# A change to a kernel

A Trainium2 kernel in Tile. Each change is traced through the code before it is run; then its result is given, and at the end why.

## The inputs

From the reference program:

~~~python
D_MODEL = 1024
BATCH = 1
SEQ = 1024
DEPTH = 1
CHUNK = 64
MIX_WIDTH = D_MODEL
ATT_WIDTH = MIX_WIDTH // 2
GMLP_WIDTH = MIX_WIDTH - ATT_WIDTH
ATT_HEAD_DIM = 64
ATT_VDIM = 2 * ATT_HEAD_DIM
ATT_HEADS = ATT_WIDTH // ATT_VDIM
Q_BLOCK = 128
GMLP_BLOCK = 128
GMLP_GROUPS = 4
GMLP_GROUP_DIM = GMLP_WIDTH // GMLP_GROUPS
IN_WIDTH = 3 * ATT_WIDTH + 2 * GMLP_WIDTH
PEER_HEADS = 8
PEER_KEYS = 128
PEER_EXPERTS = PEER_KEYS * PEER_KEYS
PEER_TOPK = 16
PEER_QDIM = 256
PEER_HALF = PEER_QDIM // 2
PEER_TOKEN_BLOCK = 128
EPS = 1e-6
kernel_name = 'hybrid_diffattn_gmlp_peer_block'
_drawn_inputs = setup_inputs
def setup_inputs(seed: int = 0) -> dict:
    key = jax.random.key(seed)
    ks = jax.random.split(key, 20)
    f32 = jnp.float32
    nrm = lambda k, shp, sc: jax.random.normal(k, shp, f32) * sc
    return {
        'x': nrm(ks[0], (BATCH, SEQ, D_MODEL), 1.0),
        'w_in': nrm(ks[1], (DEPTH, D_MODEL, IN_WIDTH), D_MODEL ** -0.5),
        'lam_q1': nrm(ks[2], (DEPTH, ATT_HEAD_DIM), 0.1),
        'lam_k1': nrm(ks[3], (DEPTH, ATT_HEAD_DIM), 0.1),
        'lam_q2': nrm(ks[4], (DEPTH, ATT_HEAD_DIM), 0.1),
        'lam_k2': nrm(ks[5], (DEPTH, ATT_HEAD_DIM), 0.1),
        'g_subln': 1.0 + nrm(ks[6], (DEPTH, ATT_VDIM), 0.02),
        'w_s': nrm(ks[7], (DEPTH, GMLP_GROUPS, GMLP_BLOCK, GMLP_BLOCK), GMLP_BLOCK ** -0.5),
        'b_s': 1.0 + nrm(ks[8], (DEPTH, GMLP_GROUPS, GMLP_BLOCK), 0.02),
        'g_gv': 1.0 + nrm(ks[9], (DEPTH, GMLP_WIDTH), 0.02),
        'g_gout': 1.0 + nrm(ks[10], (DEPTH, GMLP_WIDTH), 0.02),
        'w_out': nrm(ks[11], (DEPTH, MIX_WIDTH, D_MODEL), MIX_WIDTH ** -0.5),
        'g_mix': 1.0 + nrm(ks[12], (DEPTH, D_MODEL), 0.02),
        'g_ffn': 1.0 + nrm(ks[13], (DEPTH, D_MODEL), 0.02),
        'peer_wq': nrm(ks[14], (DEPTH, D_MODEL, PEER_HEADS * PEER_QDIM), D_MODEL ** -0.5),
        'peer_keys': nrm(ks[15], (DEPTH, PEER_HEADS, 2, PEER_KEYS, PEER_HALF), PEER_HALF ** -0.5),
        'peer_wu': nrm(ks[16], (DEPTH, PEER_EXPERTS, D_MODEL), D_MODEL ** -0.5),
        'peer_wv': nrm(ks[17], (DEPTH, PEER_EXPERTS, D_MODEL), PEER_HEADS ** -0.5),
        'g_final': 1.0 + nrm(ks[18], (D_MODEL,), 0.02),
    }
def setup_inputs(seed=0):
    import zlib
    import numpy as np
    out = dict(_drawn_inputs(seed))
    spreads = {}
    factors = {'g_subln': 10.582,
     'b_s': 26.703,
     'g_gv': 21.018,
     'g_gout': 8.636,
     'g_ffn': 8.732,
     'g_final': 8.42}
    for name, (base, spread) in spreads.items():
        noise = np.random.default_rng([zlib.crc32(name.encode()), seed]).standard_normal(out[name].shape)
        drawn = base * np.exp(spread * noise) if base else spread * noise
        out[name] = __import__('jax').numpy.asarray(drawn.astype(out[name].dtype))
    for name, factor in factors.items():
        out[name] = (out[name] * factor).astype(out[name].dtype)
    return out
~~~

## The kernel

This version passes the check below. Parts that the changes do not touch are left out, as marked.

~~~python
import concourse.bass as bass
import concourse.tile as tile
from concourse import mybir
from concourse.masks import make_identity
F32 = mybir.dt.float32
F32R = mybir.dt.float32r
BF16 = mybir.dt.bfloat16
I32 = mybir.dt.int32
U32 = mybir.dt.uint32
AF = mybir.ActivationFunctionType
ALU = mybir.AluOpType
AX = mybir.AxisListType
PSUM = bass.MemoryType.PSUM
DRAM = bass.MemoryType.DRAM
P = 128
D = 1024
NT = 1024
NB = NT // P
DC = D // P
HD = 64
NH = 4
PH = 8
K = 16
EPS = 1e-6
SLOPES = [2.0 ** (-8.0 * (h + 1) / NH) for h in range(NH)]
# ... lines 26 to 31 stand in the diff
    from contextlib import ExitStack
    with ExitStack() as ctx:
        E = ctx.enter_context
# ... lines 35 to 89 stand in the diff
            t = sm.tile([P, 8], F32, name=name + "_t", tag="rs_t")[:, :n]
            dve.tensor_scalar(v, ms, inv, EPS, ALU.mult, ALU.add)
            dve.tensor_scalar(t.bitcast(I32), v.bitcast(I32), 1, None, ALU.logical_shift_right)
            dve.tensor_scalar(y.bitcast(I32), t.bitcast(I32), -1, 0x5F3759DF, ALU.mult, ALU.add)
            for _ in range(3):
                dve.scalar_tensor_tensor(t, y, -0.5, y, op0=ALU.mult, op1=ALU.mult)
                dve.tensor_tensor(t, t, v, ALU.mult)
                dve.scalar_tensor_tensor(y, t, 1.5, y, op0=ALU.add, op1=ALU.mult)
# ... lines 98 to 152 stand in the diff
                    jk = f1.tile([P, D], BF16, name=f"jk_{b}", tag="oh")
# ... lines 154 to 160 stand in the diff
                    for dc in range(DC):
# ... lines 162 to 170 stand in the diff
                            if c == 0:
                                for h in range(NH):
                                    hs = slice(h * P, (h + 1) * P)
                                    dve.tensor_scalar(t[:, hs], ps[b][:, hs], rs[b], HD ** -0.5 / SLOPES[h], ALU.mult, ALU.mult)
                                qT[b] = f4.tile([P, NH, P], F32, name=f"qT{b}", tag="qT")
# ... lines 176 to 186 stand in the diff
                            u[b] = f4.tile([P, 512], F32, name=f"u{b}", tag="u")
                            act.activation(u[b], ps[b], AF.Gelu_apprx_tanh, scale=rs[b])
# ... lines 189 to 196 stand in the diff
                    sq = f1.tile([P, 512], F32, name=f"sq{b}", tag="sq")
                    sq3 = sq.rearrange("p (a b) -> p a b", a=4)
                    m4 = sm.tile([P, 4], F32, name=f"m4{b}", tag="m4")
                    dve.tensor_tensor(sq, gv, gv, ALU.mult)
                    dve.tensor_reduce(m4, sq3, axis=AX.X, op=ALU.add)
                    r4 = rsqrt(m4, 4, 1.0 / P, f"rg{b}")
                    dve.tensor_tensor(gv3, gv3, r4.unsqueeze(2).to_broadcast([P, 4, P]), ALU.mult)
                    dve.tensor_tensor(gv, gv, ggv_r, ALU.mult)
                    pg = smp.tile([P, 512], F32, name=f"pg{b}", tag="smp")
                    y = mix[:, 512:1024]
                    for g in range(4):
                        pe.matmul(pg[:, g * P:(g + 1) * P], wsT[:, g, :], gv[:, g * P:(g + 1) * P], start=True, stop=True)
                    for g in range(4):
                        gs = slice(g * P, (g + 1) * P)
                        dve.scalar_tensor_tensor(y[:, gs], pg[:, gs], bsT[:, g:g + 1], u[b][:, gs], op0=ALU.add, op1=ALU.mult)
                    y3 = y.rearrange("p (a b) -> p a b", a=4)
                    dve.tensor_tensor(sq, y, y, ALU.mult)
                    m4b = sm.tile([P, 4], F32, name=f"m4b{b}", tag="m4")
                    dve.tensor_reduce(m4b, sq3, axis=AX.X, op=ALU.add)
                    r4b = rsqrt(m4b, 4, 1.0 / P, f"ry{b}")
# ... lines 217 to 242 stand in the diff
                            for j in range(kn):
                                pe.transpose(pt[:, j * P:(j + 1) * P], pm[0][:, (k0 + j) * P:(k0 + j + 1) * P], ident)
                            aT = f2.tile([P, 512], F32, name=f"aT{b}_{h}_{k0}", tag="qk")
                            act.activation(aT[:, :kn * P], pt[:, :kn * P], AF.Copy)
                            for j in range(kn):
                                pe.matmul(o_ps[:, h * P:(h + 1) * P], aT[:, j * P:(j + 1) * P],
# ... lines 249 to 262 stand in the diff
                    for fc in range(DC):
# ... lines 264 to 272 stand in the diff
                        sp.dma_start(t, d["x"][b * P:(b + 1) * P, cs])
# ... lines 274 to 281 stand in the diff
                    for hf in range(2):
                        act.activation(xs[:, hf * 512:(hf + 1) * 512], x1[b, hf], AF.Square, accum_out=ms2[:, hf:hf + 1])
                    dve.tensor_tensor(ms, ms2[:, 0:1], ms2[:, 1:2], ALU.add)
                    rs2_t[b] = sel.tile([P, 1], F32, name=f"rs2_{b}", tag="rs2")
# ... lines 286 to 296 stand in the diff
                        kt = f2.tile([P, 4, P], F32, name=f"kt{c}", tag="qk")
                        sp.dma_start(kt, d["keys"][:, c * 4:(c + 1) * 4, :])
                        wk_r = {}
                        for dq in range(DC // 2):
                            wq = wp.tile([P, 4, 256], F32, name=f"wq{c}_{dq}", tag="wraw")
                            sp.dma_start(wq, d["w_q"][:, c * 4:(c + 1) * 4, dq * 256:(dq + 1) * 256])
                            wr = wp.tile([P, 2, 512], F32, name=f"wk{c}_{dq}", tag="wraw")
                            for j in range(2):
                                pk = smp.tile([P, 512], F32, name=f"pk{c}_{dq}_{j}", tag="smp")
                                for q in range(4):
                                    pe.matmul(pk[:, q * P:(q + 1) * P], wq[:, q, j * P:(j + 1) * P], kt[:, q, :],
                                              start=True, stop=True)
                                act.activation(wr[:, j, :], pk, AF.Copy)
                            sp.dma_start(wk_d[c][dq], wr)
# ... lines 311 to 327 stand in the diff
                            s_ = ps[b][:, q * P:(q + 1) * P]
                            v_, i_ = vals[b][:, h, hf, :], idxs[b][:, h, hf, :]
                            rep = sm.tile([P, P], F32, name=f"rep{b}_{c}_{q}", tag="rep")
                            dve.max(v_[:, 0:8], s_)
                            dve.max_index(i_[:, 0:8], v_[:, 0:8], s_)
                            dve.match_replace(rep, v_[:, 0:8], s_, -3e38)
                            dve.max(v_[:, 8:16], rep)
                            dve.max_index(i_[:, 8:16], v_[:, 8:16], rep)
# ... lines 336 to 342 stand in the diff
            cand = f1.tile([P, PH, 64], F32, name=f"cand{b}", tag="cand")
            dve.tensor_tensor(cand[:, :, 0:16], v1[:, :, 0:1].to_broadcast([P, PH, 16]), v2, ALU.add)
            for (i0, i1, j1, o) in ((1, 4, 8, 16), (4, 8, 4, 40)):
                ni = i1 - i0
                dve.tensor_tensor(cand[:, :, o:o + ni * j1].rearrange("p h (i j) -> p h i j", i=ni),
                                  v1[:, :, i0:i1].unsqueeze(3).to_broadcast([P, PH, ni, j1]),
                                  v2[:, :, 0:j1].unsqueeze(2).to_broadcast([P, PH, ni, j1]), ALU.add)
            dve.tensor_tensor(cand[:, :, 56:64], v1[:, :, 8:16], v2[:, :, 0:1].to_broadcast([P, PH, 8]), ALU.add)
            best = f1.tile([P, PH, K], F32, name=f"best{b}", tag="best")
            pos = f1.tile([P, PH, K], U32, name=f"pos{b}", tag="pos")
            for h in range(PH):
                c_ = cand[:, h, :]
                dve.max(best[:, h, 0:8], c_)
                dve.max_index(pos[:, h, 0:8], best[:, h, 0:8], c_)
                rep = sm.tile([P, P], F32, name=f"rc{b}_{h}", tag="rep")[:, :64]
                dve.match_replace(rep, best[:, h, 0:8], c_, -3e38)
# ... lines 359 to 371 stand in the diff
            for s_ in starts:
                dve.scalar_tensor_tensor(ii, pf, float(s_), ii, op0=ALU.is_ge, op1=ALU.add)
            dve.scalar_tensor_tensor(jj, m16, -8.0, pf, op0=ALU.mult, op1=ALU.add)
# ... lines 375 to 381 stand in the diff
            dve.tensor_scalar(t, ii, 3.0, -24.0, ALU.mult, ALU.add)
            dve.tensor_tensor(t, t, m56, ALU.mult)
            dve.tensor_tensor(jj, jj, t, ALU.add)
            idb = f1.tile([P, PH, 2, K], BF16, name=f"idb{b}", tag="idb")
            dve.tensor_copy(idb, idxs)
            got = []
            for w, (nm, src) in enumerate((("i", ii), ("j", jj))):
                oh = f1.tile([P, PH, K, K], BF16, name=f"oh{nm}{b}", tag="oh")
                s3 = src.rearrange("p (h k) -> p h k", h=PH)
# ... lines 391 to 401 stand in the diff
            act.activation(g, g, AF.Exp)
            zs = sm.tile([P, PH], F32, name=f"zs{b}", tag="zs")
# ... lines 404 to 441 stand in the diff
    def chunked(a):
        return c(a.reshape(-1, P, a.shape[-1]).transpose(1, 0, 2))
# ... lines 444 to 449 stand in the diff
    r["g_ffn"] = c(i["g_ffn"][0].reshape(DC, P).T)
    r["g_ffn_row"] = c(i["g_ffn"][0])
    r["g_final"] = c(i["g_final"])
    r["g_gv"] = c(i["g_gv"][0])
    r["g_subln"] = c(i["g_subln"][0].reshape(P, 1))
    r["g_gout"] = c(i["g_gout"][0].reshape(4, P).T)
    r["b_s"] = c(i["b_s"][0].T)
    r["lam"] = np.concatenate([i["lam_q1"][0], i["lam_k1"][0], i["lam_q2"][0], i["lam_k2"][0]])
    r["w_s"] = c(i["w_s"][0].transpose(2, 0, 1))
    r["w_q"] = c(i["peer_wq"][0].T.reshape(16, P, D).transpose(1, 0, 2))
# ... lines 460 to 465 stand in the diff
    import concourse.bacc as _bacc
    import concourse.tile as _tile
    from concourse import mybir as _mybir
    from concourse.bass_utils import run_bass_kernel_spmd as _run
    nc = _bacc.Bacc("TRN2", target_bir_lowering=False, num_devices=1)
    arrays, d = {}, {}
    for name, a in _layouts(inputs).items():
        arrays[f"in_{name}_dram"] = a
        d[name] = nc.dram_tensor(f"in_{name}_dram", a.shape, _mybir.dt.from_np(a.dtype), kind="ExternalInput").ap()
    d["out"] = nc.dram_tensor("out_0_dram", (NT, D), _mybir.dt.from_np(_np.dtype("float32")), kind="ExternalOutput").ap()
# ... lines 476 to 479 left out
~~~

## The check

Each version is built for the chip and then run in the instruction-level simulator with its race detector on. The run must end, and the outputs must be finite and agree with the reference within bounds. A version can fail by a data race, a semaphore race, a deadlock, NaN or inf, wrong values, a read of memory that it has not written, or a refusal by the build. The simulator fills memory that was never written with NaN and refuses most reads of bytes that still belong to an earlier tile. Tile gives a tile its slot at its first write; tiles of one tag take their slots in the order in which the code first writes them, while other ready work may be reordered; a deadlock over slots is found when the kernel is built. The race detector takes semaphore waits and drains, with what follows from them, as order. Queue order serves between TensorE's matmuls and transposes, except in the row-tile case below; on another engine it does not order a compute instruction's write after an earlier compute instruction's read, whatever the distance. It also counts as data races, when nothing orders them, two engines on one PSUM bank and 32-partition quadrant, reads included; two matmuls from different row tiles of one tiling mode into one bank and quadrant; and two Pool instructions in which different Q7 cores both read or both write the same 16 partitions, the cores being counted from each operand's start partition. A wait on an engine's compute instruction covers its earlier compute instructions. Most reads of SBUF or PSUM bytes last written under another tensor's name are refused, padding included.

## Change 1, to the kernel above

~~~diff
--- before.py
+++ after.py
@@ -26,6 +26,13 @@
 LAM_INIT = 0.2
 NEG = -1e30
 PASSES = [[0], [1, 2, 3], [4, 5, 6, 7]]
+GATHER = [0, 1, 2, 3]
+DENSE = [4, 5, 6, 7]
+ND = len(DENSE)
+TD = ND * P
+TB = 32
+GRP = 4
+POOL_LO = 0
 def peer_block(tc, d):
     nc = tc.nc
     dve, act, pe, pool, sp = nc.vector, nc.scalar, nc.tensor, nc.gpsimd, nc.sync
@@ -35,55 +42,36 @@
         cp = E(tc.tile_pool(name="consts", bufs=1))
         dram = E(tc.tile_pool(name="scratch", bufs=1, space=DRAM))
         sm = E(tc.tile_pool(name="small", bufs=4))
-        gat = E(tc.tile_pool(name="gather", bufs=4))
-        gacc = E(tc.tile_pool(name="gacc", bufs=2))
+        gat = E(tc.tile_pool(name="gather", bufs=5))
         gxn = E(tc.tile_pool(name="gxn", bufs=1))
-        sel = E(tc.tile_pool(name="sel", bufs=NB))
-        big = E(tc.tile_pool(name="big", bufs=3, space=PSUM))
+        sel = E(tc.tile_pool(name="sel", bufs=6))
+        tpool = E(tc.tile_pool(name="tp", bufs=1))
+        accp = E(tc.tile_pool(name="accp", bufs=4, space=PSUM))
         smp = E(tc.tile_pool(name="smp", bufs=2, space=PSUM))
+        vpsp = E(tc.tile_pool(name="vpsp", bufs=1, space=PSUM))
         ident = cp.tile([P, P], F32, name="ident")
         make_identity(nc, ident)
-        def col(name, n):
-            t = cp.tile([P, n], F32, name="c_" + name)
+        def col(pool_, name, n):
+            t = pool_.tile([P, n], F32, name="c_" + name)
             sp.dma_start(t, d[name])
             return t
-        gmix = col("g_mix", DC)
-        gffn = col("g_ffn", DC)
-        gsub = col("g_subln", 1)
-        ggout = col("g_gout", 4)
-        bsT = col("b_s", 4)
-        def row(name, n):
-            t = cp.tile([P, n], F32, name="r_" + name)
+        def row(pool_, name, n):
+            t = pool_.tile([P, n], F32, name="r_" + name)
             sp.dma_start(t, d[name].partition_broadcast(P))
             return t
-        ggv_r = row("g_gv", 512)
-        lamv = row("lam", 4 * HD)
-        wsT = cp.tile([P, 4, P], F32, name="wsT")
-        sp.dma_start(wsT, d["w_s"])
-        pool.affine_select(out=wsT, in_=wsT, compare_op=ALU.is_ge, fill=0.0, base=0,
-                           pattern=[[0, 4], [1, P]], channel_multiplier=-1)
-        wo_sc = cp.tile([P, DC], F32, name="wo_sc")
-        dve.tensor_scalar(wo_sc[:, 0:4], gsub[:, 0:1].to_broadcast([P, 4]), 1.0 - LAM_INIT, None, ALU.mult)
-        dve.tensor_copy(wo_sc[:, 4:8], ggout)
-        base_i = gat.tile([P, NT], I32, name="base_i", tag="gat")
-        base = cp.tile([P, NT], F32, name="base")
-        pool.iota(base_i, pattern=[[1, NT]], base=-(NT - P), channel_multiplier=-1)
-        dve.tensor_copy(base, base_i)
-        dve.scalar_tensor_tensor(base, base, -1.0, base, op0=ALU.mult, op1=ALU.min)
-        dve.memset(base[0:64, NT - 64:NT], NEG)
-        io_i = cp.tile([P, K], I32, name="io_i")
+        gffn = col(cp, "g_ffn", DC)
+        io_i = cp.tile([P, P], I32, name="io_i")
+        iota = cp.tile([P, P], F32, name="iota")
         iota16 = cp.tile([P, K], BF16, name="iota16")
-        pool.iota(io_i, pattern=[[1, K]], base=0, channel_multiplier=0)
-        dve.tensor_copy(iota16, io_i)
-        lj = cp.tile([P, HD], F32, name="lj")
-        ls = cp.tile([P, 2], F32, name="ls")
-        for i in range(2):
-            dve.tensor_tensor(lj, lamv[:, i * 128:i * 128 + 64], lamv[:, i * 128 + 64:i * 128 + 128], ALU.mult)
-            dve.tensor_reduce(ls[:, i:i + 1], lj, axis=AX.X, op=ALU.add)
-        le = cp.tile([P, 2], F32, name="le")
-        act.activation(le, ls, AF.Exp)
-        neglam = cp.tile([P, 1], F32, name="neglam")
-        dve.scalar_tensor_tensor(neglam, le[:, 1:2], -LAM_INIT, le[:, 0:1], op0=ALU.add, op1=ALU.subtract)
+        pool.iota(io_i, pattern=[[1, P]], base=0, channel_multiplier=0)
+        dve.tensor_copy(iota, io_i)
+        dve.tensor_copy(iota16, io_i[:, 0:K])
+        NZ = 3
+        zt = []
+        for i in range(NZ):
+            z = cp.tile([P, 4, 2, 63], F32, name=f"z{i}")
+            pool.memset(z, 0.0)
+            zt.append(z)
         def rsqrt(ms, n, inv, name):
             v = sm.tile([P, 8], F32, name=name + "_v", tag="rs_v")[:, :n]
             y = sm.tile([P, 8], F32, name=name + "_y", tag="rs_y")[:, :n]
@@ -98,55 +86,82 @@
             return y
         x1_d = [dram.tile([P, D], F32, name=f"x1_{b}") for b in range(NB)]
         wk_d = [[dram.tile([P, 2, 512], F32, name=f"wk_{c}_{q}") for q in range(DC // 2)] for c in range(4)]
-        idx_t = {}
-        g_t = {}
+        gd = [dram.tile([P, P, TB], F32, name=f"gd_{i}") for i in range(TD // TB)]
+        sel_t = {}
         rs2_t = {}
+        xd = {}
         def front():
             fs = ExitStack()
             E2 = fs.enter_context
             kv = E2(tc.tile_pool(name="kv", bufs=1))
-            tpool = E2(tc.tile_pool(name="tp", bufs=4))
             wp = E2(tc.tile_pool(name="wp", bufs=3))
             ws = E2(tc.tile_pool(name="ws", bufs=3))
             f1 = E2(tc.tile_pool(name="f1", bufs=1))
             f2 = E2(tc.tile_pool(name="f2", bufs=2))
             f3 = E2(tc.tile_pool(name="f3", bufs=3))
             f4 = E2(tc.tile_pool(name="f4", bufs=4))
-            kT = [kv.tile([P, NH, P], F32, name=f"kT{b}") for b in range(NB)]
+            gmix = col(kv, "g_mix", DC)
+            gsub = col(kv, "g_subln", 1)
+            ggout = col(kv, "g_gout", 4)
+            bsT = col(kv, "b_s", 4)
+            ggv_r = row(kv, "g_gv", 512)
+            lamv = row(f1, "lam", 4 * HD)
+            wsT = kv.tile([P, 4, P], F32, name="wsT")
+            sp.dma_start(wsT, d["w_s"])
+            pool.affine_select(out=wsT, in_=wsT, compare_op=ALU.is_ge, fill=0.0, base=0,
+                               pattern=[[0, 4], [1, P]], channel_multiplier=-1)
+            wo_sc = kv.tile([P, DC], F32, name="wo_sc")
+            dve.tensor_scalar(wo_sc[:, 0:4], gsub[:, 0:1].to_broadcast([P, 4]), 1.0 - LAM_INIT, None, ALU.mult)
+            dve.tensor_copy(wo_sc[:, 4:8], ggout)
+            base_i = gat.tile([P, NT], I32, name="base_i", tag="gat")
+            base = kv.tile([P, NT], F32, name="base")
+            pool.iota(base_i, pattern=[[1, NT]], base=-(NT - P), channel_multiplier=-1)
+            dve.tensor_copy(base, base_i)
+            dve.scalar_tensor_tensor(base, base, -1.0, base, op0=ALU.mult, op1=ALU.min)
+            dve.memset(base[0:64, NT - 64:NT], NEG)
+            lj = kv.tile([P, HD], F32, name="lj")
+            ls = kv.tile([P, 2], F32, name="ls")
+            for i in range(2):
+                dve.tensor_tensor(lj, lamv[:, i * 128:i * 128 + 64], lamv[:, i * 128 + 64:i * 128 + 128], ALU.mult)
+                dve.tensor_reduce(ls[:, i:i + 1], lj, axis=AX.X, op=ALU.add)
+            le = kv.tile([P, 2], F32, name="le")
+            act.activation(le, ls, AF.Exp)
+            neglam = kv.tile([P, 1], F32, name="neglam")
+            dve.scalar_tensor_tensor(neglam, le[:, 1:2], -LAM_INIT, le[:, 0:1], op0=ALU.add, op1=ALU.subtract)
+            kT = kv.tile([P, NH, NT], F32, name="kT")
             vv = [kv.tile([P, 512], F32, name=f"v{b}") for b in range(NB)]
-            def split_w(src, sc, name):
+            def split_w(src, name):
                 hi = ws.tile([P, 512], F32R, name=name + "h", tag="wh")
                 lo = ws.tile([P, 512], F32R, name=name + "l", tag="wl")
-                act.activation(hi, src, AF.Copy, scale=sc)
-                dve.scalar_tensor_tensor(lo, src, sc, hi, op0=ALU.mult, op1=ALU.subtract)
+                act.activation(hi, src, AF.Copy)
+                dve.tensor_tensor(lo, src, hi, ALU.subtract)
                 return hi, lo
             def mm3(ps, sh, sl, wh, wl, first, last):
                 pe.matmul(ps, sh, wh, start=first, stop=False)
                 pe.matmul(ps, sh, wl, start=False, stop=False)
                 pe.matmul(ps, sl, wh, start=False, stop=last)
-            def transpose_split(src, scale, name):
-                hi = tpool.tile([P, DC, P], F32R, name=name + "h", tag="th")
-                lo = tpool.tile([P, DC, P], F32R, name=name + "l", tag="tl")
+            def transpose_split(src, sc, hi, lo, i, name):
+                ts_ = slice(i * P, (i + 1) * P)
                 for q in range(2):
                     pt = smp.tile([P, 512], F32, name=f"{name}p{q}", tag="smp")
                     for j in range(4):
                         pe.transpose(pt[:, j * P:(j + 1) * P], src[:, (q * 4 + j) * P:(q * 4 + j + 1) * P], ident)
-                    h_, l_ = hi[:, q * 4:q * 4 + 4, :], lo[:, q * 4:q * 4 + 4, :]
-                    pt3 = pt.rearrange("p (a b) -> p a b", a=4)
-                    act.activation(h_, pt3, AF.Copy)
-                    dve.tensor_tensor(l_, pt3, h_, ALU.subtract)
-                return hi, lo
+                    for j in range(4):
+                        c = q * 4 + j
+                        pj = pt[:, j * P:(j + 1) * P]
+                        act.activation(hi[:, c, ts_], pj, AF.Copy, scale=sc[:, c:c + 1])
+                        dve.scalar_tensor_tensor(lo[:, c, ts_], pj, sc[:, c:c + 1], hi[:, c, ts_],
+                                                 op0=ALU.mult, op1=ALU.subtract)
+            def pair(nb, name):
+                return [tpool.tile([P, DC, nb * P], F32R, name=name + x, tag="t" + x) for x in "hl"]
             def banks(blocks, name):
-                r = {}
-                for i, b in enumerate(blocks):
-                    if i % 2 == 0:
-                        t = big.tile([P, 2, 512], F32, name=f"{name}_{b}", tag="big")
-                    r[b] = t[:, i % 2, :]
-                return r
+                return {b: accp.tile([P, 512], F32, name=f"{name}_{b}", tag="acc") for b in blocks}
             for pi, blocks in enumerate(PASSES):
                 nbk = len(blocks)
-                xT, rs = {}, {}
-                for b in blocks:
+                rs = {}
+                at = {b: slice(i * P, (i + 1) * P) for i, b in enumerate(blocks)}
+                xT = pair(nbk, f"xT{pi}")
+                for i, b in enumerate(blocks):
                     xt = f2.tile([P, D], F32, name=f"x_{b}", tag="x4k")
                     sp.dma_start(xt, d["x"][b * P:(b + 1) * P, :])
                     ms = sm.tile([P, 1], F32, name=f"ms_{b}", tag="ms")
@@ -154,7 +169,13 @@
                     act.activation(jk, xt, AF.Square, accum_out=ms)
                     rs[b] = f4.tile([P, 1], F32, name=f"rs_{b}", tag="rs")
                     dve.tensor_copy(rs[b], rsqrt(ms, 1, 1.0 / D, f"rx{b}"))
-                    xT[b] = transpose_split(xt, None, f"xT{b}")
+                    xc = f2.tile([P, DC, P], F32, name=f"xc_{b}", tag="x4k")
+                    sp.dma_start(xc, d["xT"][:, :, b * P:(b + 1) * P])
+                    for c in range(DC):
+                        h_ = xT[0][:, c, at[b]]
+                        act.activation(h_, xc[:, c, :], AF.Copy, scale=gmix[:, c:c + 1])
+                        dve.scalar_tensor_tensor(xT[1][:, c, at[b]], xc[:, c, :], gmix[:, c:c + 1], h_,
+                                                 op0=ALU.mult, op1=ALU.subtract)
                 qT, gvn, u = {}, {}, {}
                 for c in range(5):
                     ps = banks(blocks, f"win{c}")
@@ -162,9 +183,9 @@
                         if dc % 2 == 0:
                             wr = wp.tile([P, 2, 512], F32, name=f"wi_{pi}_{c}_{dc}", tag="wraw")
                             sp.dma_start(wr, d["w_in"][:, dc:dc + 2, c * 512:(c + 1) * 512])
-                        wh, wl = split_w(wr[:, dc % 2, :], gmix[:, dc:dc + 1], f"wi{pi}_{c}_{dc}")
+                        wh, wl = split_w(wr[:, dc % 2, :], f"wi{pi}_{c}_{dc}")
                         for b in blocks:
-                            mm3(ps[b], xT[b][0][:, dc, :], xT[b][1][:, dc, :], wh, wl, dc == 0, dc == DC - 1)
+                            mm3(ps[b], xT[0][:, dc, at[b]], xT[1][:, dc, at[b]], wh, wl, dc == 0, dc == DC - 1)
                     for b in blocks:
                         if c < 2:
                             t = f2.tile([P, 512], F32, name=f"qk{c}_{b}", tag="qk")
@@ -176,11 +197,11 @@
                                 dst = qT[b]
                             else:
                                 act.activation(t, ps[b], AF.Copy, scale=rs[b])
-                                dst = kT[b]
+                                dst = kT[:, :, b * P:(b + 1) * P]
                             pt = smp.tile([P, 512], F32, name=f"qkp{c}_{b}", tag="smp")
                             for h in range(NH):
                                 pe.transpose(pt[:, h * P:(h + 1) * P], t[:, h * P:(h + 1) * P], ident)
-                            act.activation(dst.rearrange("p a b -> p (a b)"), pt, AF.Copy)
+                            act.activation(dst, pt.rearrange("p (a b) -> p a b", a=NH), AF.Copy)
                         elif c == 2:
                             act.activation(vv[b], ps[b], AF.Copy, scale=rs[b])
                         elif c == 3:
@@ -189,8 +210,8 @@
                         else:
                             gvn[b] = f2.tile([P, 512], F32, name=f"gv{b}", tag="gv")
                             act.activation(gvn[b], ps[b], AF.Gelu_apprx_tanh, scale=rs[b])
-                mixT = {}
-                for b in blocks:
+                mixT = pair(nbk, f"mT{pi}")
+                for bi, b in enumerate(blocks):
                     mix = f2.tile([P, D], F32, name=f"mix{b}", tag="x4k")
                     gv = gvn[b]
                     gv3 = gv.rearrange("p (a b) -> p a b", a=4)
@@ -217,26 +238,31 @@
                     dve.tensor_tensor(y3, y3, r4b.unsqueeze(2).to_broadcast([P, 4, P]), ALU.mult)
                     L = (b + 1) * P
                     boff = NT - L
-                    o_ps = smp.tile([P, 512], F32, name=f"ops{b}", tag="smp")
+                    o_ps = accp.tile([P, 512], F32, name=f"ops{b}", tag="acc")
+                    iz = sm.tile([P, NH], F32, name=f"iz{b}", tag="iz")
                     for h in range(NH):
                         pm = []
-                        rz = sm.tile([P, 2], F32, name=f"rz{b}_{h}", tag="rz")
                         z = sm.tile([P, 2], F32, name=f"z{b}_{h}", tag="z")
                         for m in range(2):
-                            s_ps = big.tile([P, NT], F32, name=f"s{b}_{h}_{m}", tag="big")
-                            for kb in range(b + 1):
-                                pe.matmul(s_ps[:, kb * P:(kb + 1) * P], qT[b][m * HD:(m + 1) * HD, h, :],
-                                          kT[kb][m * HD:(m + 1) * HD, h, :], start=True, stop=True)
                             t = f3.tile([P, NT], F32, name=f"t{b}_{h}_{m}", tag="t")
-                            nm = sm.tile([P, 1], F32, name=f"nm{b}_{h}_{m}", tag="nm")
-                            dve.tensor_tensor_reduce(t[:, :L], s_ps[:, :L], base[:, boff:], -SLOPES[h], 3e38,
-                                                     ALU.add, ALU.min, nm)
-                            act.activation(t[:, :L], t[:, :L], AF.Exp, scale=-1.0, bias=nm, accum_out=z[:, m:m + 1])
+                            nm = sm.tile([P, 2], F32, name=f"nm{b}_{h}_{m}", tag="nm")
+                            nq = (L + 511) // 512
+                            for q in range(nq):
+                                l0, l1 = q * 512, min(L, q * 512 + 512)
+                                s_ps = accp.tile([P, 512], F32, name=f"s{b}_{h}_{m}_{q}", tag="acc")
+                                pe.matmul(s_ps[:, :l1 - l0], qT[b][m * HD:(m + 1) * HD, h, :],
+                                          kT[m * HD:(m + 1) * HD, h, l0:l1], start=True, stop=True)
+                                dve.tensor_tensor_reduce(t[:, l0:l1], s_ps[:, :l1 - l0], base[:, boff + l0:boff + l1],
+                                                         -SLOPES[h], 3e38, ALU.add, ALU.min, nm[:, q:q + 1])
+                            if nq == 2:
+                                dve.tensor_tensor(nm[:, 0:1], nm[:, 0:1], nm[:, 1:2], ALU.min)
+                            act.activation(t[:, :L], t[:, :L], AF.Exp, scale=-1.0, bias=nm[:, 0:1], accum_out=z[:, m:m + 1])
                             pm.append(t)
-                        dve.reciprocal(rz, z)
-                        dve.tensor_tensor(rz[:, 1:2], rz[:, 1:2], neglam, ALU.mult)
-                        dve.tensor_scalar(pm[1][:, :L], pm[1][:, :L], rz[:, 1:2], None, ALU.mult)
-                        dve.scalar_tensor_tensor(pm[0][:, :L], pm[0][:, :L], rz[:, 0:1], pm[1][:, :L], op0=ALU.mult, op1=ALU.add)
+                        cz = sm.tile([P, 1], F32, name=f"cz{b}_{h}", tag="cz")
+                        dve.reciprocal(iz[:, h:h + 1], z[:, 0:1])
+                        dve.reciprocal(cz, z[:, 1:2])
+                        dve.scalar_tensor_tensor(cz, cz, z[:, 0:1], neglam, op0=ALU.mult, op1=ALU.mult)
+                        dve.scalar_tensor_tensor(pm[0][:, :L], pm[1][:, :L], cz, pm[0][:, :L], op0=ALU.mult, op1=ALU.add)
                         for k0 in range(0, b + 1, 4):
                             kn = min(4, b + 1 - k0)
                             pt = smp.tile([P, 512], F32, name=f"at{b}_{h}_{k0}", tag="smp")
@@ -249,14 +275,15 @@
                                           vv[k0 + j][:, h * P:(h + 1) * P], start=(k0 + j == 0), stop=(k0 + j == b))
                     o = mix[:, 0:512]
                     o3 = o.rearrange("p (a b) -> p a b", a=4)
-                    act.activation(o, o_ps, AF.Copy)
+                    for h in range(NH):
+                        act.activation(o3[:, h, :], o_ps[:, h * P:(h + 1) * P], AF.Copy, scale=iz[:, h:h + 1])
                     sq2 = f1.tile([P, 512], F32, name=f"sq2{b}", tag="sq")
                     dve.tensor_tensor(sq2, o, o, ALU.mult)
                     m4c = sm.tile([P, 4], F32, name=f"m4c{b}", tag="m4")
                     dve.tensor_reduce(m4c, sq2.rearrange("p (a b) -> p a b", a=4), axis=AX.X, op=ALU.add)
                     r4c = rsqrt(m4c, 4, 1.0 / P, f"ro{b}")
                     dve.tensor_tensor(o3, o3, r4c.unsqueeze(2).to_broadcast([P, 4, P]), ALU.mult)
-                    mixT[b] = transpose_split(mix, None, f"mT{b}")
+                    transpose_split(mix, wo_sc, mixT[0], mixT[1], bi, f"mT{b}")
                 x1, msq = {}, {}
                 for hf in range(2):
                     ps = banks(blocks, f"wo{hf}")
@@ -264,9 +291,9 @@
                         if fc % 2 == 0:
                             wr = wp.tile([P, 2, 512], F32, name=f"wo_{pi}_{hf}_{fc}", tag="wraw")
                             sp.dma_start(wr, d["w_out"][:, fc:fc + 2, hf * 512:(hf + 1) * 512])
-                        wh, wl = split_w(wr[:, fc % 2, :], wo_sc[:, fc:fc + 1], f"wo{pi}_{hf}_{fc}")
+                        wh, wl = split_w(wr[:, fc % 2, :], f"wo{pi}_{hf}_{fc}")
                         for b in blocks:
-                            mm3(ps[b], mixT[b][0][:, fc, :], mixT[b][1][:, fc, :], wh, wl, fc == 0, fc == DC - 1)
+                            mm3(ps[b], mixT[0][:, fc, at[b]], mixT[1][:, fc, at[b]], wh, wl, fc == 0, fc == DC - 1)
                     for b in blocks:
                         t = f4.tile([P, 512], F32, name=f"x1_{b}_{hf}", tag=("qT", "u")[hf])
                         cs = slice(hf * 512, (hf + 1) * 512)
@@ -274,8 +301,10 @@
                         dve.tensor_tensor(t, t, ps[b], ALU.add)
                         sp.dma_start(x1_d[b][:, cs], t)
                         x1[b, hf] = t
-                xsT = {}
-                for b in blocks:
+                xsT = pair(nbk, f"sT{pi}")
+                if blocks == DENSE:
+                    xd["T"] = xsT
+                for bi, b in enumerate(blocks):
                     ms2 = sm.tile([P, 2], F32, name=f"ms2_{b}", tag="ms2")
                     ms = sm.tile([P, 1], F32, name=f"ms2s_{b}", tag="ms")
                     xs = f2.tile([P, D], F32, name=f"xs_{b}", tag="x4k")
@@ -286,11 +315,11 @@
                     dve.tensor_copy(rs2_t[b], rsqrt(ms, 1, 1.0 / D, f"rf{b}"))
                     for hf in range(2):
                         act.activation(xs[:, hf * 512:(hf + 1) * 512], x1[b, hf], AF.Copy, scale=rs2_t[b])
-                    xsT[b] = transpose_split(xs, None, f"sT{b}")
+                    transpose_split(xs, gffn, xsT[0], xsT[1], bi, f"sT{b}")
                 vals, idxs = {}, {}
                 for b in blocks:
-                    vals[b] = f4.tile([P, PH, 2, K], F32, name=f"vals{b}", tag="vals")
-                    idxs[b] = f4.tile([P, PH, 2, K], U32, name=f"idxs{b}", tag="idxs")
+                    vi = f4.tile([P, 2, PH, 2, K], F32, name=f"vi{b}", tag="qT")
+                    vals[b], idxs[b] = vi[:, 0], vi[:, 1].bitcast(U32)
                 for c in range(4):
                     ps = banks(blocks, f"sc{c}")
                     if pi == 0:
@@ -311,17 +340,17 @@
                             wk_r[dq] = wr
                             for j in range(2):
                                 dc = dq * 2 + j
-                                wh, wl = split_w(wr[:, j, :], gffn[:, dc:dc + 1], f"wk{pi}_{c}_{dc}")
+                                wh, wl = split_w(wr[:, j, :], f"wk{pi}_{c}_{dc}")
                                 for b in blocks:
-                                    mm3(ps[b], xsT[b][0][:, dc, :], xsT[b][1][:, dc, :], wh, wl, dc == 0, dc == DC - 1)
+                                    mm3(ps[b], xsT[0][:, dc, at[b]], xsT[1][:, dc, at[b]], wh, wl, dc == 0, dc == DC - 1)
                     else:
                         for dc in range(DC):
                             if dc % 2 == 0:
                                 wr = wp.tile([P, 2, 512], F32, name=f"wk_{pi}_{c}_{dc}", tag="wraw")
                                 sp.dma_start(wr, wk_d[c][dc // 2])
-                            wh, wl = split_w(wr[:, dc % 2, :], gffn[:, dc:dc + 1], f"wk{pi}_{c}_{dc}")
+                            wh, wl = split_w(wr[:, dc % 2, :], f"wk{pi}_{c}_{dc}")
                             for b in blocks:
-                                mm3(ps[b], xsT[b][0][:, dc, :], xsT[b][1][:, dc, :], wh, wl, dc == 0, dc == DC - 1)
+                                mm3(ps[b], xsT[0][:, dc, at[b]], xsT[1][:, dc, at[b]], wh, wl, dc == 0, dc == DC - 1)
                     for b in blocks:
                         for q in range(4):
                             h, hf = (c * 4 + q) // 2, q % 2
@@ -336,7 +365,8 @@
                 for b in blocks:
                     select(b, vals[b], idxs[b], f1, f2)
                 for b in blocks:
-                    gather(b)
+                    if b in GATHER:
+                        gather(b)
             fs.close()
         def select(b, vals, idxs, f1, f2):
             v1, v2 = vals[:, :, 0, :], vals[:, :, 1, :]
@@ -359,13 +389,13 @@
                 dve.max(best[:, h, 8:16], rep)
                 dve.max_index(pos[:, h, 8:16], best[:, h, 8:16], rep)
             n = PH * K
-            pf = f1.tile([P, n], F32, name=f"pf{b}", tag="pf")
+            pf = f1.tile([P, n], BF16, name=f"pf{b}", tag="pf")
             dve.tensor_copy(pf, pos.rearrange("p h k -> p (h k)"))
-            m16 = f1.tile([P, n], F32, name=f"m16{b}", tag="m16")
-            m40 = f1.tile([P, n], F32, name=f"m40{b}", tag="m40")
-            m56 = f1.tile([P, n], F32, name=f"m56{b}", tag="m56")
-            ii = f1.tile([P, n], F32, name=f"ii{b}", tag="ii")
-            jj = f1.tile([P, n], F32, name=f"jj{b}", tag="jj")
+            m16 = f1.tile([P, n], BF16, name=f"m16{b}", tag="m16")
+            m40 = f1.tile([P, n], BF16, name=f"m40{b}", tag="m40")
+            m56 = f1.tile([P, n], BF16, name=f"m56{b}", tag="m56")
+            ii = f1.tile([P, n], BF16, name=f"ii{b}", tag="ii")
+            jj = f1.tile([P, n], BF16, name=f"jj{b}", tag="jj")
             dve.tensor_scalar(ii, pf, 16.0, None, ALU.is_ge)
             dve.tensor_copy(m16, ii)
             starts = [24, 32, 40, 44, 48, 52] + list(range(56, 64))
@@ -375,7 +405,7 @@
             dve.scalar_tensor_tensor(jj, ii, -8.0, jj, op0=ALU.mult, op1=ALU.add)
             dve.tensor_scalar(m40, pf, 40.0, None, ALU.is_ge)
             dve.tensor_scalar(m56, pf, 56.0, None, ALU.is_ge)
-            t = f1.tile([P, n], F32, name=f"tt{b}", tag="tt")
+            t = f1.tile([P, n], BF16, name=f"tt{b}", tag="tt")
             dve.tensor_scalar(t, ii, 4.0, -16.0, ALU.mult, ALU.add)
             dve.tensor_tensor(t, t, m40, ALU.mult)
             dve.tensor_tensor(jj, jj, t, ALU.add)
@@ -391,11 +421,9 @@
                 io4 = iota16.unsqueeze(1).unsqueeze(1).to_broadcast([P, PH, K, K])
                 dve.tensor_tensor(oh, s3.unsqueeze(3).to_broadcast([P, PH, K, K]), io4, ALU.is_equal)
                 dve.tensor_tensor(oh, oh, idb[:, :, w, :].unsqueeze(2).to_broadcast([P, PH, K, K]), ALU.mult)
-                r = f1.tile([P, n], F32, name=f"r{nm}{b}", tag="r" + nm)
+                r = sel.tile([P, n], F32, name=f"r{nm}{b}", tag="r" + nm)
                 dve.tensor_reduce(r.rearrange("p (h k) -> p h k", h=PH), oh, axis=AX.X, op=ALU.add)
                 got.append(r)
-            idx_t[b] = sel.tile([P, n], I32, name=f"idx{b}", tag="idx")
-            dve.scalar_tensor_tensor(idx_t[b], got[0], 128.0, got[1], op0=ALU.mult, op1=ALU.add)
             g = sel.tile([P, n], F32, name=f"g{b}", tag="g")
             g3 = g.rearrange("p (h k) -> p h k", h=PH)
             dve.tensor_tensor(g3, best, best[:, :, 0:1].to_broadcast([P, PH, K]), ALU.subtract)
@@ -404,38 +432,150 @@
             dve.tensor_reduce(zs, g3, axis=AX.X, op=ALU.add)
             dve.reciprocal(zs, zs)
             dve.tensor_tensor(g3, g3, zs.unsqueeze(2).to_broadcast([P, PH, K]), ALU.mult)
-            g_t[b] = g
+            sel_t[b] = (got[0], got[1], g)
+        def transposed(src, name, dt, dst):
+            pt = smp.tile([P, 512], F32, name=name + "p", tag="smp")
+            pe.transpose(pt[:, 0:P], src, ident)
+            dve.tensor_copy(dst, pt[:, 0:P])
+            return dst
+        def finish(b, y, g_row):
+            ms = sm.tile([P, 1], F32, name=f"ms3_{b}", tag="ms")
+            jk = gxn.tile([P, D], BF16, name=f"jk3_{b}", tag="jk")
+            act.activation(jk, y, AF.Square, accum_out=ms)
+            r = rsqrt(ms, 1, 1.0 / D, f"rl{b}")
+            dve.scalar_tensor_tensor(y, y, r, g_row, op0=ALU.mult, op1=ALU.mult)
+            sp.dma_start(d["out"][b * P:(b + 1) * P, :], y)
+        def grow(name, b):
+            t = gat.tile([P, D], F32, name=f"{name}_{b}", tag="gat")
+            sp.dma_start(t, d[name].partition_broadcast(P))
+            return t
         def gather(b):
             n = PH * K
-            acc = gacc.tile([P, D], F32, name=f"acc{b}", tag="acc")
-            sp.dma_start(acc, x1_d[b])
+            i1, i2, g = sel_t[b]
+            ef = sel.tile([P, n], F32, name=f"ef{b}", tag="ef")
+            dve.scalar_tensor_tensor(ef, i1, 128.0, i2, op0=ALU.mult, op1=ALU.add)
+            idx = sel.tile([P, n], I32, name=f"idx{b}", tag="idx")
+            dve.tensor_copy(idx, ef)
+            idxT = transposed(ef, f"et{b}", I32, sel.tile([P, P], I32, name=f"idxT{b}", tag="idxT"))
             xn = gxn.tile([P, D], F32, name=f"xn{b}", tag="xn")
-            gffn_r = gat.tile([P, D], F32, name=f"gffn_r{b}", tag="gat")
-            sp.dma_start(gffn_r, d["g_ffn_row"].partition_broadcast(P))
-            dve.scalar_tensor_tensor(xn, acc, rs2_t[b], gffn_r, op0=ALU.mult, op1=ALU.mult)
-            h = gacc.tile([P, n], F32, name=f"h{b}", tag="h")
-            def fetch(j, src, nm):
-                t = gat.tile([P, D], F32, name=f"{nm}{b}_{j}", tag="gat")
+            x1 = gat.tile([P, D], F32, name=f"gx1{b}", tag="gat")
+            sp.dma_start(x1, x1_d[b])
+            gr = grow("g_ffn_row", b)
+            dve.scalar_tensor_tensor(xn, x1, rs2_t[b], gr, op0=ALU.mult, op1=ALU.mult)
+            h = gxn.tile([P, n], F32, name=f"h{b}", tag="h")
+            def fetch(src, ix, nm):
+                t = gat.tile([P, D], F32, name=f"{nm}", tag="gat")
                 pool.indirect_dma_start(out=t, out_offset=None, in_=d[src],
-                                        in_offset=bass.IndirectOffsetOnAxis(ap=idx_t[b][:, j:j + 1], axis=0))
+                                        in_offset=bass.IndirectOffsetOnAxis(ap=ix, axis=0))
                 return t
             for j in range(n):
-                t = fetch(j, "w_u", "u")
+                t = fetch("w_u", idx[:, j:j + 1], f"u{b}_{j}")
                 dve.tensor_tensor_reduce(t, t, xn, 1.0, 0.0, ALU.mult, ALU.add, h[:, j:j + 1])
-            a = gacc.tile([P, n], F32, name=f"a{b}", tag="a")
+            a = gxn.tile([P, n], F32, name=f"a{b}", tag="a")
             act.activation(a, h, AF.Gelu_apprx_tanh)
-            dve.tensor_tensor(a, a, g_t[b], ALU.mult)
-            for j in range(n):
-                t = fetch(j, "w_v", "v")
-                dve.scalar_tensor_tensor(acc, t, a[:, j:j + 1], acc, op0=ALU.mult, op1=ALU.add)
-            ms = sm.tile([P, 1], F32, name=f"ms3_{b}", tag="ms")
-            gfin_r = gat.tile([P, D], F32, name=f"gfin_r{b}", tag="gat")
-            sp.dma_start(gfin_r, d["g_final"].partition_broadcast(P))
-            act.activation(xn, acc, AF.Square, accum_out=ms)
-            r = rsqrt(ms, 1, 1.0 / D, f"rl{b}")
-            dve.scalar_tensor_tensor(acc, acc, r, gfin_r, op0=ALU.mult, op1=ALU.mult)
-            sp.dma_start(d["out"][b * P:(b + 1) * P, :], acc)
+            dve.tensor_tensor(a, a, g, ALU.mult)
+            aT = transposed(a, f"at{b}", F32, gxn.tile([P, P], F32, name=f"aT{b}", tag="aT"))
+            aT4 = aT.rearrange("p (g t) -> p g t", g=4)
+            vps = vpsp.tile([P, 2, 512], F32, name=f"vps{b}", tag="vps")
+            for tt in range(32):
+                z = zt[(tt // 2) % NZ]
+                if tt % 2 == 0:
+                    dve.tensor_copy(z[:, :, :, 31], aT4[:, :, tt:tt + 2])
+                for q in range(4):
+                    t_ = 32 * q + tt
+                    v = fetch("w_v", idxT[:, t_:t_ + 1], f"v{b}_{t_}")
+                    for hf in range(2):
+                        pe.matmul(vps[32 * q:32 * q + 32, hf, :], z[:, q, tt % 2, 31 - tt:63 - tt],
+                                  v[:, hf * 512:(hf + 1) * 512], start=(tt == 0), stop=(tt == 31),
+                                  skip_group_check=True)
+            y = gxn.tile([P, D], F32, name=f"y{b}", tag="xn")
+            sp.dma_start(y, x1_d[b])
+            dve.tensor_tensor(y, y, vps.rearrange("p a b -> p (a b)"), ALU.add)
+            finish(b, y, grow("g_final", b))
+        def dense():
+            fs = ExitStack()
+            E2 = fs.enter_context
+            d1 = E2(tc.tile_pool(name="d1", bufs=1))
+            d2 = E2(tc.tile_pool(name="d2", bufs=2))
+            dA = E2(tc.tile_pool(name="dA", bufs=GRP))
+            xh, xl = xd["T"]
+            acc = {}
+            for b in DENSE:
+                acc[b] = d1.tile([P, D], F32, name=f"dacc{b}")
+                sp.dma_start(acc[b], x1_d[b])
+            def vbuf(x, dt, name):
+                return d1.tile([P, GRP, D], dt, name=name, tag="v" + x)
+            for bi, b in enumerate(DENSE):
+                i1, i2, g = sel_t[b]
+                gT = d2.tile([P, 3, P], F32, name=f"gT{b}", tag="gT")
+                for k_, s_ in enumerate((i1, i2, g)):
+                    transposed(s_, f"gt{b}_{k_}", F32, gT[:, k_, :])
+                for c in range(P // TB):
+                    ci = bi * (P // TB) + c
+                    st = vbuf("hl"[ci % 2], F32, f"st{ci}").rearrange("p a (b t) -> p (a b) t", t=TB)
+                    for t0 in range(0, TB, 4):
+                        t_ = c * TB + t0
+                        oh2 = d2.tile([P, 4, P], F32, name=f"oh2_{ci}_{t0}", tag="oh2")
+                        oh1 = d2.tile([P, 4, P], F32, name=f"oh1_{ci}_{t0}", tag="oh1")
+                        dve.tensor_tensor(oh2, gT[:, 1, t_:t_ + 4].unsqueeze(2).to_broadcast([P, 4, P]),
+                                          iota.unsqueeze(1).to_broadcast([P, 4, P]), ALU.is_equal)
+                        for j in range(4):
+                            dve.tensor_scalar(oh1[:, j, :], iota, gT[:, 0, t_ + j:t_ + j + 1],
+                                              gT[:, 2, t_ + j:t_ + j + 1], ALU.is_equal, ALU.mult)
+                        pg = smp.tile([P, 512], F32, name=f"pgg{ci}_{t0}", tag="smp")
+                        for j in range(4):
+                            pe.matmul(pg[:, j * P:(j + 1) * P], oh2[:, j, :], oh1[:, j, :], start=True, stop=True)
+                        act.activation(st[:, :, t0:t0 + 4], pg.rearrange("p (t i) -> p i t", t=4), AF.Copy)
+                    sp.dma_start(gd[ci], st)
+            for gi in range(P // GRP):
+                gg = d2.tile([P, TD // TB, GRP, TB], F32, name=f"gg{gi}", tag="gg")
+                for ci in range(TD // TB):
+                    sp.dma_start(gg[:, ci], gd[ci][:, gi * GRP:(gi + 1) * GRP, :])
+                vh, vl = vbuf("h", F32R, f"vh{gi}"), vbuf("l", F32R, f"vl{gi}")
+                ah, al = [], []
+                for k_ in range(GRP):
+                    e = gi * GRP + k_
+                    ur = d2.tile([P, D], F32, name=f"ur{e}", tag="ur")
+                    sp.dma_start(ur, d["w_uT"][e])
+                    uh = d2.tile([P, D], F32R, name=f"uh{e}", tag="uh")
+                    ul = d2.tile([P, D], F32R, name=f"ul{e}", tag="ul")
+                    act.activation(uh, ur, AF.Copy)
+                    dve.tensor_tensor(ul, ur, uh, ALU.subtract)
+                    hp = accp.tile([P, 512], F32, name=f"hp{e}", tag="acc")
+                    for dc in range(DC):
+                        ds_ = slice(dc * P, (dc + 1) * P)
+                        pe.matmul(hp[:, :TD], uh[:, ds_], xh[:, dc, :], start=(dc == 0), stop=False)
+                        pe.matmul(hp[:, :TD], uh[:, ds_], xl[:, dc, :], start=False, stop=False)
+                        pe.matmul(hp[:, :TD], ul[:, ds_], xh[:, dc, :], start=False, stop=(dc == DC - 1))
+                    ga = d2.tile([P, TD // TB, TB], F32, name=f"ga{e}", tag="ga")
+                    act.activation(ga.rearrange("p a b -> p (a b)"), hp[:, :TD], AF.Gelu_apprx_tanh)
+                    dve.tensor_tensor(ga, ga, gg[:, :, k_, :], ALU.mult)
+                    gf = ga.rearrange("p a b -> p (a b)")
+                    a_h = dA.tile([P, TD], F32R, name=f"ah{e}", tag="ah")
+                    a_l = dA.tile([P, TD], F32R, name=f"al{e}", tag="al")
+                    act.activation(a_h, gf, AF.Copy)
+                    dve.tensor_tensor(a_l, gf, a_h, ALU.subtract)
+                    ah.append(a_h)
+                    al.append(a_l)
+                    vr = d2.tile([P, D], F32, name=f"vr{e}", tag="vr")
+                    sp.dma_start(vr, d["w_v"][e * P:(e + 1) * P, :])
+                    act.activation(vh[:, k_, :], vr, AF.Copy)
+                    dve.tensor_tensor(vl[:, k_, :], vr, vh[:, k_, :], ALU.subtract)
+                for bi, b in enumerate(DENSE):
+                    bs = slice(bi * P, (bi + 1) * P)
+                    for hf in range(2):
+                        hs = slice(hf * 512, (hf + 1) * 512)
+                        op = accp.tile([P, 512], F32, name=f"op{gi}_{b}_{hf}", tag="acc")
+                        for k_ in range(GRP):
+                            pe.matmul(op, ah[k_][:, bs], vh[:, k_, hs], start=(k_ == 0), stop=False)
+                            pe.matmul(op, ah[k_][:, bs], vl[:, k_, hs], start=False, stop=False)
+                            pe.matmul(op, al[k_][:, bs], vh[:, k_, hs], start=False, stop=(k_ == GRP - 1))
+                        dve.tensor_tensor(acc[b][:, hs], acc[b][:, hs], op, ALU.add)
+            for b in DENSE:
+                finish(b, acc[b], grow("g_final", b))
+            fs.close()
         front()
+        dense()
 def _layouts(inputs):
     import numpy as np
     c = np.ascontiguousarray
@@ -444,6 +584,7 @@
     i = {k: np.asarray(v) for k, v in inputs.items()}
     r = {}
     r["x"] = c(i["x"].reshape(NT, D))
+    r["xT"] = chunked(r["x"].T)
     r["w_in"] = chunked(i["w_in"][0])
     r["w_out"] = chunked(i["w_out"][0])
     r["g_mix"] = c(i["g_mix"][0].reshape(DC, P).T)
@@ -460,6 +601,7 @@
     r["keys"] = c(i["peer_keys"][0].reshape(16, P, P).transpose(2, 0, 1))
     r["w_u"] = c(i["peer_wu"][0])
     r["w_v"] = c(i["peer_wv"][0])
+    r["w_uT"] = c(i["peer_wu"][0].reshape(P, P, DC, P).transpose(0, 3, 2, 1).reshape(P, P, D))
     return r
 def kernel(**inputs):
     import numpy as _np
~~~

### Trace

1. Hunks in order.
- Constants: `GATHER`, `DENSE`, `TD=512`, `TB=32`, `GRP=4`.
- Pools: `gat` 5 slots, `sel` 6, `tp` 1 (now outermost), PSUM `accp` 4, `smp` 2, `vpsp` 1; `gacc` and `big` go.
- Consts: most move to `kv`; `iota` and three `z` tiles are added.
- `front`: one `kT`, scales moved from weights to activations, `pair` on tags `th`/`tl`, `xc` from `d["xT"]`.
- Attention: 512-column chunks, `iz`/`cz`, `o_ps` in tag `acc`.
- Selection: bf16 temporaries, `vi` on tag `qT`, `ri`/`rj` in `sel`.
- `gather`: v-sum on TensorE into `vps`.
- `dense`: new pools `d1`, `d2`, `dA`, DRAM `gd`.
- Layouts: `xT`, `w_uT`.

2. PSUM space. Tag `acc` is [P,512] F32, one bank, times 4; `smp` is one bank times 2; `vps` [P,2,512] is two banks. The total is 4+2+2 = 8 banks of 2 KiB, exactly PSUM. No other tag is opened in these pools, so this closes.

3. Can tag `acc` deadlock in the last pass? At c=4, ps of blocks 4 to 7 hold all four banks. `gvn` has two slots, so blocks 6 and 7 wait for gv4 and gv5 to be released. Block 4's `pg` matmuls need only DVE work on gv4, and they release it; gv6 is then written and a bank returns. gv7 waits on block 5, whose `sq` follows block 4's `sq2`. Block 4's attention must therefore run with ps7 still held: three banks remain, one for `o_ps` and two for score chunks. Slots come from the free pool, so it advances and no cycle forms.

4. Attention values. For b=0, L=128 and nq=1, so only `nm[:, 0:1]` is written and read. For b=4, L=640: chunks 0:512 and 512:640, base slices 384:896 and 896:1024. For b=7 the chunks are 0:512 and 512:1024. The minimum of both columns feeds Exp. `cz` is z0·neglam/z1, and `iz`=1/z0 is applied at the copy out of `o_ps`, so the old sum p0/z0 + neglam·p1/z1 is kept. `kT` is read only to column L, written by c=1 in this or an earlier pass. Values agree.

5. Moved scales. gmix now multiplies `xc` by input feature, `wo_sc` multiplies the transposed mix with column c = feature chunk, and gffn multiplies xsT. Each contraction index matches the weight row that carried the factor before. In `transpose_split`, ACT and DVE alternate on one `smp` bank; Tile serializes same-bank accesses of two engines within a tensor. Closed.

6. `gather`'s PSUM accumulation. For tt=0 the lhsT window is 31:63, so column 31 lands at row 0; for tt=16 the window is 15:47, row 16; for tt=31 it is 0:32, row 31. The zeros around column 31 are never overwritten. Do the four `start` matmuls in one bank clear each other's bits? Per the Trainium skill's PSUM page, a first matmul clears bits only over the bank and the 32-partition quadrants it writes, and q selects a separate quadrant. All use K=128, hence one row tile. Closed.

7. `dense` indices. `oh2` puts i2 on output partitions, `oh1` puts i1 in columns with weight g; `gd` is [i2, i1, t]. `w_uT[e]` is [feature, dc, i2] for i1=e, and w_v rows e·128.. are indexed by i2. For gi=0 and gi=31 the i1 slices are 0:4 and 124:128. `st` rearranged from [P,4,1024] is [P,128,32], wholly written over t0=0..28 before its DMA. Consistent.

8. SBUF per partition, outer pools, with tiles padded to 32 bytes.
- `consts`: 512+32+512+512+32+3·2016 = 7648.
- `small`: 4·(11·32+512) = 3456.
- `gather`: 5·4096 = 20480.
- `gxn`: 4096+3·512+2048 = 7680.
- `sel`: 6·(32+6·512) = 18624.
- `tp`: th and tl at 8·512·4 = 16384 each, 32768.
- Sum 90656, live through `front` and `dense` alike, since all are entered on `ctx`.

9. SBUF during `front`.
- `kv`: kT 16384, eight v 16384, base 4096, wsT 2048, g_gv 2048, lj 256, eight small 256: 41472.
- `wp` 12288, `ws` 12288.
- `f1`: lam 1024, oh 4096, sq 2048, cand 2048, best 512, pos 512, seven bf16 temporaries 1792, idb 512: 12544.
- `f2` 16384, `f3` 12288, `f4` 128+8192+8192 = 16512.
- Sum 123776; with the outer pools 214432 bytes.

10. The limit. The Trainium skill's SBUF page gives 224 KiB active less a 16 KiB descriptor scratch, about 208 KiB = 212992 bytes. `front` is 1440 bytes over. Calibration on the passing kernel: outer pools 10368+3328+16384+10240+4096+8448 = 52864; front 32768+32768+24576+14336+16384+12288+24704 = 157824; total 210688, 2304 bytes below the limit. The method agrees with a kernel that built.

11. SBUF during `dense`, where a small padding error could not decide.
- `d1`: four dacc 16384, vh 16384, vl 16384 (st shares them): 49152.
- `d2`: 2·(gT 1536 + oh2 2048 + oh1 2048 + gg 16·4·32·4=8192 + ur, uh, ul 12288 + ga 2048 + vr 4096) = 2·32256 = 64512.
- `dA`: 4·(2048+2048) = 16384.
- Sum 130048; with 90656 it is 220704 bytes, 7712 above 212992. `fs.close()` frees only front's pools, and `tp` must stay because `xh, xl = xd["T"]` reads it. No printed line shrinks the scratch.

12. Remaining slots: `sel` tiles of blocks 6 and 7 take slots released by earlier gathers, and vi follows x1 in tag `qT` after its last read. Both advance. bf16 temporaries hold integers below 256, exact.

13. Weighing. Data order, banks and values close; the riskiest new access otherwise is the quadrant accumulation in `vps`, closed in step 6. The space totals exceed the stated limit in both phases, and that would be met at build, before any run. The remaining doubt is the exact usable size, given only as approximate. The forecast is a refusal for lack of SBUF.

Verdict before the run: the build refuses it (chance of passing: 36 in 100).

### Result

The version was refused by the build.

~~~text
ValueError: Not enough space for pool "f4" with 16.125 kb per partition, max_allocated=0 in MemoryType.SB. There was 14.5625 kb per partition left
  Pool allocated at kernel.py:102
  line 619, in kernel: peer_block(tc, d)
  line 40, in peer_block: with ExitStack() as ctx:
~~~

## Trying a fix

Steps 8 to 11 found this fault. Pool "f4" is step 9's 16512 bytes (16.125 kb); 14.5625 kb were left, so `front` is short 1600 bytes. The same limit makes step 11's `dense` short 7872, so both phases need room: `ef` for both, shared tags for `dense`.

~~~diff
--- before.py
+++ after.py
@@ -453,5 +453,5 @@
             n = PH * K
             i1, i2, g = sel_t[b]
-            ef = sel.tile([P, n], F32, name=f"ef{b}", tag="ef")
+            ef = gxn.tile([P, n], F32, name=f"ef{b}", tag="ef")
             dve.scalar_tensor_tensor(ef, i1, 128.0, i2, op0=ALU.mult, op1=ALU.add)
             idx = sel.tile([P, n], I32, name=f"idx{b}", tag="idx")
@@ -516,6 +516,6 @@
                     for t0 in range(0, TB, 4):
                         t_ = c * TB + t0
-                        oh2 = d2.tile([P, 4, P], F32, name=f"oh2_{ci}_{t0}", tag="oh2")
-                        oh1 = d2.tile([P, 4, P], F32, name=f"oh1_{ci}_{t0}", tag="oh1")
+                        oh2 = d2.tile([P, 4, P], F32, name=f"oh2_{ci}_{t0}", tag="ur")
+                        oh1 = d2.tile([P, 4, P], F32, name=f"oh1_{ci}_{t0}", tag="vr")
                         dve.tensor_tensor(oh2, gT[:, 1, t_:t_ + 4].unsqueeze(2).to_broadcast([P, 4, P]),
                                           iota.unsqueeze(1).to_broadcast([P, 4, P]), ALU.is_equal)
~~~

Moving `ef` from six slots to one saves 2560 bytes in both phases, against 1600 needed in `front`. Sharing `ur` and `vr` saves 8192 more in `dense`, leaving 2880 bytes. Each `ef` ends at its copy and transpose; all `oh1` and `oh2` tiles precede the expert loads, so no slot cycle appears. Faults hidden behind the refusal, in PSUM slots or in `dense`, are the main risk. Chance of passing: 77 in 100.

The patched version passed the check.

The pass confirms that both phases now fit; the patched version was not run on a chip. The patch cures the fault for the check. It gives up some overlap: a block's `ef` waits for the previous block's copy and transpose, and the first `ur` and `vr` tiles wait for `oh2` and `oh1` slots. Nothing of the change's method goes. Four slots for `gat` would free 4096 bytes in each phase, by these sums enough for `front` but not, alone, for `dense`; this was not run. The `dense` shortage was not shown alone, nor either hunk tested alone.

## Why change 1 failed

A pool must fit in the SBUF bytes left per partition while every enclosing pool is still open; the build's message applies this rule. Before the change the kernel's sum was 210688 bytes, under the limit, and no `dense` phase was stacked on the outer pools. In `front` the change adds 10176 bytes in `sel`, 5984 in `consts` and `kv` together, 4096 in `gat`, 3584 in `gxn` and 128 in `small`. It frees only 20224, of which 10240 are `gacc`, 8192 are in `f4` and 1792 are in `f1`, so the sum grows by 3744 to 214432.

On a chip. The build refuses this version, so no program exists and nothing reaches a chip.

The trace in hindsight. The forecast was right. Steps 8 to 10 decided it: the pool sums recount.

Step 10 is false in "`front` is 1440 bytes over": the message gives 1600. Against the counted pools, the implied limit is 212832, not 212992; whether 160 bytes are reserved or uncounted is not shown. The passing kernel was therefore 2144 bytes below the limit, not 2304. The doubt in step 13 about the usable size is settled to that degree.

Step 11 found a second shortage, which against the implied limit is 7872 bytes. No run showed it, since `front` stops the build first. The patched version, which passed, sums to 209952 in `dense`: it frees 2560 through `ef` and 8192 through `oh2` and `oh1`.

To carry over. When a change deepens pools, adds outer pools and moves constants between them, add up every tag times its slots for each phase with all enclosing pools still open, and calibrate the sum on the passing kernel when the margin is a few KiB.
